# A change to a kernel

A Trainium2 kernel in raw Bass. Each change is traced through the code before it is run; then its result is given, and at the end why.

## The inputs

From the reference program:

~~~python
D_MODEL = 1024
BATCH = 1
SEQ = 1024
DEPTH = 2
SSD_HEADS = 8
SSD_HEAD_DIM = 64
SSD_GROUPS = 2
SSD_STATE = 128
SSD_CONV = 5
SSD_CHUNK = 128
SSD_INNER = SSD_HEADS * SSD_HEAD_DIM
SSD_XBC = SSD_INNER + 2 * SSD_GROUPS * SSD_STATE
GMLP_GROUPS = 4
GMLP_GROUP_DIM = 64
GMLP_WIDTH = GMLP_GROUPS * GMLP_GROUP_DIM
GMLP_CHUNK = 128
ATTN_HEADS = 4
ATTN_HEAD_DIM = 64
ATTN_WIDTH = ATTN_HEADS * ATTN_HEAD_DIM
ATTN_WINDOWS = (128, 512, 2048)
ATTN_DILATIONS = (1, 4, 16)
REL_BUCKETS = 32
REL_MAX_DISTANCE = 1024
MIX_WIDTH = SSD_INNER + GMLP_WIDTH + ATTN_WIDTH
IN_WIDTHS = (SSD_XBC, SSD_INNER, 2 * SSD_HEADS, GMLP_WIDTH, GMLP_WIDTH, ATTN_WIDTH, ATTN_WIDTH, ATTN_WIDTH)
IN_WIDTH = SSD_XBC + SSD_INNER + 2 * SSD_HEADS + 2 * GMLP_WIDTH + 3 * ATTN_WIDTH
FFN_DIM = 2816
FFN_CONV = 3
NORM_EPS = 1e-6
NEG_INF = -1e30
kernel_name = 'hybrid_ssd_gmlp_dilated_attn_encoder'
_drawn_inputs = setup_inputs
def setup_inputs(seed: int = 0) -> dict:
    key = jax.random.key(seed)
    ks = jax.random.split(key, 24)
    nrm = lambda k, shape, scale: jax.random.normal(k, shape, jnp.float32) * scale
    dt0 = jnp.exp(jax.random.uniform(ks[5], (DEPTH, 2, SSD_HEADS), jnp.float32,
                                     math.log(1e-3), math.log(1e-1)))
    return {
        'x': nrm(ks[0], (BATCH, SEQ, D_MODEL), 1.0),
        'mix_norm_gain': 1.0 + nrm(ks[1], (DEPTH, D_MODEL), 0.02),
        'w_in': nrm(ks[2], (DEPTH, D_MODEL, IN_WIDTH), D_MODEL ** -0.5),
        'ssd_conv_w': nrm(ks[3], (DEPTH, SSD_CONV, SSD_XBC), SSD_CONV ** -0.5),
        'ssd_conv_b': nrm(ks[4], (DEPTH, SSD_XBC), 0.02),
        'ssd_dt_bias': dt0 + jnp.log(-jnp.expm1(-dt0)),
        'ssd_a_log': jnp.log(jax.random.uniform(ks[6], (DEPTH, 2, SSD_HEADS), jnp.float32, 1.0, 16.0)),
        'ssd_d': 1.0 + nrm(ks[7], (DEPTH, SSD_HEADS), 0.02),
        'ssd_out_gain': 1.0 + nrm(ks[8], (DEPTH, SSD_INNER), 0.02),
        'gmlp_v_gain': 1.0 + nrm(ks[9], (DEPTH, GMLP_WIDTH), 0.02),
        'gmlp_w_s': nrm(ks[10], (DEPTH, GMLP_GROUPS, GMLP_CHUNK, GMLP_CHUNK), GMLP_CHUNK ** -0.5),
        'gmlp_b_s': 1.0 + nrm(ks[11], (DEPTH, GMLP_GROUPS, GMLP_CHUNK), 0.02),
        'attn_q_gain': 1.0 + nrm(ks[12], (DEPTH, ATTN_HEAD_DIM), 0.02),
        'attn_k_gain': 1.0 + nrm(ks[13], (DEPTH, ATTN_HEAD_DIM), 0.02),
        'rel_bias_table': nrm(ks[14], (REL_BUCKETS, ATTN_HEADS), 0.2),
        'w_out': nrm(ks[15], (DEPTH, MIX_WIDTH, D_MODEL), MIX_WIDTH ** -0.5),
        'ffn_norm_gain': 1.0 + nrm(ks[16], (DEPTH, D_MODEL), 0.02),
        'ffn_w_up': nrm(ks[17], (DEPTH, D_MODEL, 2 * FFN_DIM), D_MODEL ** -0.5),
        'ffn_conv_w': nrm(ks[18], (DEPTH, FFN_CONV, 2 * FFN_DIM), FFN_CONV ** -0.5),
        'ffn_conv_b': nrm(ks[19], (DEPTH, 2 * FFN_DIM), 0.02),
        'ffn_w_down': nrm(ks[20], (DEPTH, FFN_DIM, D_MODEL), FFN_DIM ** -0.5),
    }
def setup_inputs(seed=0):
    import zlib
    import numpy as np
    out = dict(_drawn_inputs(seed))
    spreads = {}
    factors = {'ssd_d': 7.777,
     'ssd_out_gain': 3.649,
     'gmlp_v_gain': 7.428,
     'gmlp_b_s': 7.479,
     'attn_q_gain': 8.0,
     'attn_k_gain': 8.0,
     'rel_bias_table': 4.821,
     'ffn_norm_gain': 3.344,
     'ffn_conv_b': 3.377}
    for name, (base, spread) in spreads.items():
        noise = np.random.default_rng([zlib.crc32(name.encode()), seed]).standard_normal(out[name].shape)
        drawn = base * np.exp(spread * noise) if base else spread * noise
        out[name] = __import__('jax').numpy.asarray(drawn.astype(out[name].dtype))
    for name, factor in factors.items():
        out[name] = (out[name] * factor).astype(out[name].dtype)
    return out
~~~

## The kernel

This version passes the check below. Parts that the changes do not touch are left out, as marked.

~~~python
import concourse.bass as bass
from concourse import mybir
from contextlib import ExitStack
import numpy as np
F32 = mybir.dt.float32
F32R = mybir.dt.float32r
ALU = mybir.AluOpType
ACT = mybir.ActivationFunctionType
AX = mybir.AxisListType
P = 128
DEPTH, SEQ, DM = 2, 1024, 1024
KT = DM // P
NT = SEQ // P
HALF = 512
HEADS, HD, GROUPS, STATE = 8, 64, 2, 128
INNER = HEADS * HD
XBC_T = (INNER + 2 * GROUPS * STATE) // P
CONV = 5
GG, GW = 4, 256
AH_, AD, AW = 4, 64, 256
FFN = 2816
FT = FFN // P
UC = 256
NG = FFN // UC
XBC_U = XBC_T * P // UC
QKV_U, TOK_U = 3, 4
# ... lines 27 to 29 left out
SLOTS = 2
EPS = 1e-6
NBUCK = 32
STEPS = NT * AH_
A_XBC = QKV_U * NT
A_TOK = A_XBC + 2 * XBC_T
A_UP = A_TOK + TOK_U * NT
A_FILLS = A_UP + 8 * NG
A_BANK = ([0, 1, 2, 5, 3, 4, 6, 0] + [(1, 2, 0)[i % 3] for i in range(2 * NT)]
          + [i % 2 for i in range(2 * XBC_T + TOK_U * NT)])
B_FILLS = 4 * OUT_U + 16 * NG
BF = 2 * KT
W_ORDER = [(dt, th) for dt in range(4) for th in range(2)] + [(dt, th) for th in range(2) for dt in range(4, KT)]
T_ORDER = [(dt, th) for th in range(2) for dt in range(KT)]
# ... lines 44 to 47 left out
    for i, (_, th) in enumerate(norm_order(n)):
        if th in seen:
# ... lines 50 to 70 left out
        self.eng, self.sem, self.per = eng, sem, per_pass
# ... lines 72 to 79 left out
def trunk(nc, xT, wst, params, consts, onehot, lnrow, table, outT):
    xspill = nc.dram_tensor("xspill", (P, KT, SEQ), F32, kind="Internal").ap()
    xbc_d = nc.dram_tensor("xbc_d", (NT, P, XBC_T, P), F32, kind="Internal").ap()
# ... lines 83 to 87 left out
    with ExitStack() as ctx:
        top = [-(-nc.sbuf_base // 32) * 32]
        def place(name, shape, at=None, dt=F32):
            size = 4 * int(np.prod(shape[1:]))
            if at is None:
                at = top[0]
                top[0] += -(-size // 32) * 32
            return nc.alloc_sbuf_tensor_at(name, shape, dt, offset=at)
        RAW = place("RAW", [P, 2, 1024])
        WH = place("WH", [P, SLOTS, 2048], dt=F32R)
# ... lines 98 to 115 stand in the diff
        EA = place("EA", [P, 16])
        VSS = place("VSS", [P, NT])
        VR = place("VR", [P, NT])
        YSS = place("YSS", [P, NT, 2])
# ... lines 120 to 125 stand in the diff
        QGN = place("QGN", [P, 1])
        ident, tri_f, tri_b, ones = (CST[:, i * P:(i + 1) * P] for i in range(4))
# ... lines 128 to 134 left out
        x_at = top[0]
        top[0] += KT * SEQ * 4
        X = place("X", [P, KT, SEQ], x_at)
# ... lines 138 to 143 stand in the diff
        SQ = place("SQ", [P, 4, HALF], u_at + 24576)
        HF = place("HF", [P, 4, HALF], u_at + 32768)
        ROW = place("ROW", [AH_, 2 * SEQ], u_at + 40992)
# ... lines 147 to 164 stand in the diff
        JUNK = place("JUNK", [P, GROUPS, 256], u_at + 16384)
# ... lines 166 to 172 stand in the diff
        CVG = place("CVG", [P, 2, SEQ], u_at + 24608)
        CVV = place("CVV", [P, 2, SEQ], u_at + 32800)
# ... lines 175 to 193 left out
        PS = ctx.enter_context(nc.psum_tensor("PS", [P, 8, HALF], F32))
        def sem(name):
            return ctx.enter_context(nc.semaphore(name))
# ... lines 197 to 201 left out
        a_full, a_free, b_full, b_free = sem("a_full"), sem("a_free"), sem("b_full"), sem("b_free")
# ... lines 203 to 207 left out
        wdt_ready, pad_zero = sem("wdt_ready"), sem("pad_zero")
# ... lines 209 to 212 left out
        gv_done, vinv_ready, vr_ready, v_step = sem("gv_done"), sem("vinv_ready"), sem("vr_ready"), sem("v_step")
        dtf_full, dtf_ready = sem("dtf_full"), sem("dtf_ready")
# ... lines 215 to 221 stand in the diff
            sem("ra_t_full"), sem("ra_bst"), sem("ra_xw"), sem("ra_s_full"), sem("ra_done"), sem("ra_step"))
        ast_ready, t_full, bst_ready, xs_ready = sem("ast_ready"), sem("t_full"), sem("bst_ready"), sem("xs_ready")
# ... lines 224 to 229 left out
        qsq_ready, qinv_ready, st_done = sem("qsq_ready"), sem("qinv_ready"), sem("st_done")
        qr_ready, qn_ready, qt_full, qt_ready, q_step = (
# ... lines 232 to 237 stand in the diff
        yn_ready, yt_full, yh_ready, yl_ready = sem("yn_ready"), sem("yt_full"), sem("yh_ready"), sem("yl_ready")
# ... lines 239 to 241 left out
        def settle(eng):
            eng.sem_inc(settled, 1)
        def bank(b, n=1):
            return PS[:, b, :] if n == 1 else PS[:, b:b + n, :].rearrange("p a b -> p (a b)")
        def half(th):
            return slice(th * HALF, (th + 1) * HALF)
        def own(h):
# ... lines 249 to 254 stand in the diff
                def unit(u):
                    for hf in range(2):
                        sp.wait_ge(w_ready, (l * UNITS + u) * 2 + hf + 1)
                        sp.dma_start(RAW[:, hf, :], wst[l * UNITS + u, hf]).then_inc(raw_full[hf], 16)
                if last - first == 1:
# ... lines 260 to 264 left out
            sp.dma_start(CST[:], consts[:, :]).then_inc(cst_in, 16)
            for i in range(4):
                k, th = slice(i % 2 * 4, i % 2 * 4 + 4), i // 2
                sp.dma_start(X[:, k, half(th)], xT[:, k, half(th)]).then_inc(x_in[i], 16)
            def toe(l, j):
                i, h = divmod(j, AH_)
                if j < 2:
                    sp.wait_ge(qt_full, l * 4 + 2)
                else:
                    sp.wait_ge(lg_ready, l * STEPS + j - 1)
# ... lines 275 to 277 left out
            def gates(l, c):
                sp.wait_ge(zg_used, l * NT + c + 1)
                sp.dma_start(ZG[:, c % 2], tok_d[0:4, :, c, :].rearrange("u p n -> p u n")
                             ).then_inc(zg_full[c % 2], 16)
            for l in range(DEPTH):
                if l == 0:
                    weights(l, 0, 4)
                    sp.wait_ge(row_sb, 1)
                    sp.dma_start(row_d[:, :], ROW[:]).then_inc(row_out, 16)
                    sp.wait_ge(row_out, 16)
# ... lines 288 to 291 left out
                    sp.wait_ge(toe_out, 16 * AH_)
# ... lines 293 to 301 left out
                for par in range(2):
                    sp.wait_ge(xbc_out[par], (l + 1) * 16 * (XBC_T // 2))
# ... lines 304 to 312 stand in the diff
                            settle(sp)
                        sp.wait_ge(av_done, (l + 1) * STEPS)
# ... lines 315 to 321 stand in the diff
                sp.wait_ge(yn_ready, (l + 1) * NT)
                sp.wait_ge(yt_full, 2 + (l + 1) * NT)
                sp.dma_start(X[:], xspill[:, :, :]).then_inc(x_back, 16)
                weights(l, 14, UNITS)
            sp.wait_ge(b_free, BF + 4 + DEPTH * B_FILLS)
            sp.dma_start(outT[:, :, :], X[:]).then_inc(y_out, 16)
            sp.wait_ge(y_out, 16)
        @block.gpsimd
        def _(pool):
            pool.sem_inc(w_ready, 2)
            with pool.Fori(0, DEPTH * UNITS // SLOTS) as r:
                for s in range(SLOTS):
                    for hf in range(2):
                        n = (r * SLOTS + s) * 2 + hf
                        pool.wait_ge(raw_full[hf], 16 * (r * SLOTS + s + 1))
                        if hf == 0:
                            pool.wait_ge(w_used, r * SLOTS + s + 1)
# ... lines 339 to 342 left out
                        nc.gpsimd.tensor_tensor(WL[:, s, hf * 1024:(hf + 1) * 1024], RAW[:, hf, :],
                                                hi.bitcast(F32), ALU.subtract).then_inc(w_ready, 1)
        @block.tensor
        def _(pe):
# ... lines 347 to 400 left out
            def tokens_part(s, t, k, b, release=False):
                tok, cols = slice(t * P, (t + 1) * P), slice(k * UC, (k + 1) * UC)
# ... lines 403 to 444 left out
            for l in range(DEPTH):
                a0, b0 = l * A_FILLS, l * B_FILLS
# ... lines 447 to 500 left out
                for f in range(2 * XBC_T):
                    if f in between:
                        between[f]()
                    u, (ct, th) = QKV_U + f // 4, divmod(f % 4, 2)
                    if f % 4 == 0:
                        unit_ready(l, u)
                    bank_ready(a0, A_XBC + f)
                    columns_tile(u, u % SLOTS, ct, th, A_BANK[A_XBC + f], f % 4 == 0).then_inc(a_full, 1)
# ... lines 509 to 520 stand in the diff
                    pe.wait_ge(pr_ready, sb + j + 1)
                    if sb + j:
                        pe.wait_ge(pta_ready, sb + j)
                        pe.wait_ge(ptd_ready, sb + j)
                    for t in range(NT):
                        last = nc.tensor.transpose(PS[:, 4 + t // 4, (t % 4) * P:(t % 4 + 1) * P],
                                                   LG[:, j % 2, t * P:(t + 1) * P], ident)
# ... lines 528 to 542 stand in the diff
                scores(0)
                for j in range(STEPS):
# ... lines 545 to 547 left out
                    tokens_tile(a0, A_TOK + j, u, t)
                    if j + 1 < STEPS:
                        scores(j + 1)
# ... lines 551 to 565 stand in the diff
                    pe.wait_ge(ra_bst, n + 1)
                    pe.wait_ge(ra_xw, n + 1)
                    if not first:
                        pe.wait_ge(ra_done, n)
                    for g in range(GROUPS):
                        last = nc.tensor.matmul(PS[:, 2 + 3 * par, g * 256:(g + 1) * 256],
# ... lines 572 to 589 stand in the diff
                    ra_state(i - 1, 1 - par)
# ... lines 591 to 593 left out
                def chunk_turn(i2, par):
# ... lines 595 to 615 left out
                def chunk(i2, par, end):
# ... lines 617 to 620 left out
                    for d in range(2):
                        for g in range(GROUPS):
                            cols = slice(g * 256, (g + 1) * 256)
# ... lines 624 to 635 left out
                    pe.sem_inc(xbs_used, 1)
# ... lines 637 to 639 left out
                    for g in range(GROUPS):
                        last = nc.tensor.matmul(PS[:, 7, g * 256:(g + 1) * 256], BC[:, 0, g, :],
# ... lines 642 to 648 stand in the diff
                        sums(n + 1, 1)
                    pe.wait_ge(xs_ready, n + 1)
                    pe.wait_ge(chunk_done, 1 + n)
                    for g in range(GROUPS):
                        pe.wait_ge(w_masked, 2 + n * 2 + g + 1)
                        for h in range(4):
                            e = g * 4 + h
# ... lines 656 to 662 stand in the diff
                for c in range(NT):
                    chunk(c // 2, c % 2, c == NT - 1)
                pe.wait_ge(yz_ready, 2 + (l + 1) * NT)
                for c in range(NT):
                    n, par = l * NT + c, c % 2
                    pe.wait_ge(yl_ready, 1 + n)
                    for k in (4, 5, 6, 7, 0, 1, 2, 3):
# ... lines 670 to 676 stand in the diff
                n = 2 * l + 1
                for i, (dt, th) in enumerate(W_ORDER):
                    u, ct = divmod(dt, 2)
                    s = (IN_U + u) % SLOTS
# ... lines 681 to 687 left out
                def up(g, unit, s, part):
                    columns_unit(l, unit, s, a0 + A_UP + g * 8 + part * 4, True)
                def down(g, unit, s, spread=False):
                    unit_ready(l, unit)
                    pe.wait_ge(act_ready, 1 + (l * NG + g) * 2 + 2)
                    n0 = b0 + 4 * OUT_U + g * 16
                    for i, (dt, th) in enumerate(T_ORDER):
                        if spread and i == 10:
                            norm_spread(2 * l + 2, 0)
                        if spread and i == 13:
                            norm_back(2 * l + 2, 0)
                        tok = half(th)
                        pe.wait_ge(b_free, BF + n0 + i + 1)
                        for k in range(2):
                            last = mm3(bank(4 + i % 4), wtile(s, k * 1024 + dt * P),
                                       (AHI[:, k, tok], ALO[:, k, tok]), k == 0, k == 1,
                                       w_used if i == k == 0 else None)
                        last.then_inc(b_full, 1)
# ... lines 706 to 718 stand in the diff
            A = nc.scalar.activation
            def squares(n, b_value, first, end):
                for i in range(first, end):
# ... lines 722 to 732 left out
                    A(to, X[:, dt, half(th)], ACT.Square).then_inc(sq_ready, 1)
            def root(n, th):
                act.wait_ge(inv_ready, 2 * n + th + 1)
                A(IR[:, th], MS[:, th], ACT.Sqrt).then_inc(rs_ready, 1)
            def high_norm(n, th, first, end):
                for k in range(first, end):
                    i = (2 * n + th) * KT + k
                    act.wait_ge(hf_ready, i + 1)
# ... lines 741 to 747 stand in the diff
                high_norm(0, 0, 0, 4)
# ... lines 749 to 787 left out
            for l in range(DEPTH):
                a0, b0 = l * A_FILLS, l * B_FILLS
# ... lines 790 to 827 left out
                def tap(ti):
# ... lines 829 to 833 left out
                    act.wait_ge(a_free, 4 + a0 + A_XBC + 2 * ti + 2)
                    if ti >= 2:
                        act.wait_ge(xbc_out[ti % 2], 16 * (l * (XBC_T // 2) + ti // 2))
# ... lines 837 to 839 left out
                def silu_out(ti):
                    act.wait_ge(conv_done, l * XBC_T + ti + 1)
                    A(CV[:, ti % 2, :], CV[:, ti % 2, :], ACT.Silu).then_inc(silu_done, 1)
                    act.wait_ge(silu_done, l * XBC_T + ti + 1)
                    act.dma_start(xbc_d[:, :, ti, :].rearrange("c p n -> p c n"),
                                  CV[:, ti % 2, :].rearrange("p (c n) -> p c n", c=NT)).then_inc(xbc_out[ti % 2], 16)
                def softplus():
# ... lines 847 to 850 left out
                    A(SPL[:], SPL[:], ACT.Ln, bias=1.0).then_inc(sp_ready, 1)
                def decays():
                    act.wait_ge(acs_ready, l + 1)
                    A(LDT[:], U[:], ACT.Ln)
                    A(EACS[:], ACS[:], ACT.Exp)
                    A(CDEC[:], CDEC[:], ACT.Exp)
                    step.then(A(DEC[:], DEC[:], ACT.Exp))
# ... lines 858 to 863 stand in the diff
                act.wait_ge(dtf_full, l + 1)
                A(DTF[:], PS[0:32, 2:4, :].rearrange("p a b -> p (a b)"), ACT.Copy).then_inc(dtf_ready, 1)
# ... lines 866 to 880 left out
                sb = l * STEPS
                def exps(j):
                    i, h = divmod(j, AH_)
                    act.wait_ge(lg_ready, sb + j + 1)
                    A(LG[:, j % 2, :], LG[:, j % 2, :], ACT.Exp, scale=-1.0, bias=MN[:, h:h + 1],
# ... lines 886 to 894 stand in the diff
                        if q < 2:
                            act.wait_ge(xbc_out[q], 16 * (l + 1) * (XBC_T // 2))
                        else:
                            act.wait_ge(tok_out[q % 2], 16 * (l * 4 + q // 2))
                    act.wait_ge(a_full, a0 + A_TOK + j + 1)
                    A(ST[:, q % 2, t, :], PS[:, A_BANK[A_TOK + j], 0:UC], ACT.Copy).then_inc(a_free, 1)
                def gate(q):
                    act.wait_ge(a_free, 4 + a0 + A_TOK + 4 * q + 4)
                    A(ST[:, q % 2], ST[:, q % 2], ACT.Silu if q < 4 else ACT.Gelu_apprx_tanh).then_inc(st_done, 1)
# ... lines 904 to 906 left out
                    if q >= 6:
                        for t in range(4):
# ... lines 909 to 911 left out
                            A(GSQ[:], ST[:, q % 2, t, :], ACT.Square, accum_out=VSS[:, n:n + 1]).then_inc(gv_done, 1)
# ... lines 913 to 921 stand in the diff
                        gate(j // 4)
                for i in range(NT):
                    n, par = l * NT + i, i % 2
                    act.wait_ge(ra_t_full, n + 1)
                    A(BSTA[:, par, :], PS[:, 1 + 3 * par, 0:GROUPS * STATE], ACT.Copy).then_inc(ra_bst, 1)
                    if i == 3:
                        act.wait_ge(vinv_ready, l + 1)
                        A(VR[:], VSS[:], ACT.Sqrt).then_inc(vr_ready, 1)
# ... lines 930 to 938 left out
                for c in range(NT):
                    n, par = l * NT + c, c % 2
                    act.wait_ge(ab_full, 1 + n * 4)
                    A(AST[:], DTA[:, c, :], ACT.Copy).then_inc(ast_ready, 1)
                    act.wait_ge(t_full, n + 1)
                    act.wait_ge(yz_ready, n + 1)
                    A(XS[:, par], bank(0), ACT.Copy).then_inc(xs_ready, 1)
# ... lines 946 to 971 left out
                with act.Fori(0, NG) as g:
                    n = l * NG + g
                    af = a0 + A_UP + g * 8
                    def take(x):
                        part, ct = divmod(x, 2)
                        act.wait_ge(f_conv, 1 + n * 4 + max(x - 1, 0))
                        for th in range(2):
                            f = 2 * x + th
                            act.wait_ge(a_full, af + f + 1)
                            A(FPAD[:, x % 2, 1 + th * HALF:1 + (th + 1) * HALF], bank(f % 4), ACT.Copy
                              ).then_inc(a_free, 1)
                        act.wait_ge(a_free, 4 + af + 2 * x + 2)
                        if part:
                            act.wait_ge(act_ready, 1 + n * 2)
                        at = PAR["ffn_conv"][0] + (part * FT + ct) * 4
                        A((CVG, CVV)[part][:, ct, :], FPAD[:, x % 2, 1:1 + SEQ], ACT.Identity,
                          scale=PARM[:, bass.ds(g * 8 + at + 1, 1)], bias=PARM[:, bass.ds(g * 8 + at + 3, 1)]
                          ).then_inc(f_tap, 1)
# ... lines 990 to 1006 left out
        def _(dve):
            TT, STT, TS = nc.vector.tensor_tensor, nc.vector.scalar_tensor_tensor, nc.vector.tensor_scalar
# ... lines 1009 to 1098 left out
            dve.sem_inc(xbs_used, 2)
            dve.sem_inc(zg_used, 2)
            for l in range(DEPTH):
                a0, b0 = l * A_FILLS, l * B_FILLS
                if l == 0:
                    first_norm()
                    dve.sem_inc(b_free, BF)
# ... lines 1106 to 1124 stand in the diff
                        h = f % 2 * 2 + x
                        dve.wait_ge(qh_ready, l * 2 * AH_ + 2 * f + x + 1)
                        STT(lo[own(h), h // 2, :], bank(6, 2)[own(h)], gain[own(h)],
                            hi[own(h), h, :].bitcast(F32), ALU.mult, ALU.subtract).then_inc(qt_ready, 1)
                step = Steps(dve, q_step, 4)
                step.begin(l)
                for m in range(2):
                    dve.wait_ge(qsq_ready, l * 2 + m + 1)
                    step.then(nc.vector.reduce_sum(QSS[:, m], JUNK8[:].rearrange("p t (h e) -> p (t h) e", e=AD), AX.X))
# ... lines 1134 to 1145 stand in the diff
                cstep.begin(l)
                def conv5(ti):
                    dve.wait_ge(tap_done, l * XBC_T + ti + 1)
                    for n, j in enumerate((0, 1, 3, 4)):
                        ins = STT(CV[:, ti % 2, :], PAD[:, ti % 2, j:j + SEQ],
# ... lines 1151 to 1160 left out
                TT(U[:], U[:], raw[:, :, 16:32], ALU.add).then_inc(u_ready, 1)
# ... lines 1162 to 1175 left out
                TT(DEC[:], tot, ACS[:], ALU.subtract).then_inc(acs_ready, 1)
# ... lines 1177 to 1180 left out
                TT(NACS[:], LDT[:], ACS[:], ALU.subtract).then_inc(ldt_ready, 1)
                for ti in range(3, XBC_T - 1):
                    conv5(ti)
                sb = l * STEPS
                def logits(j):
                    h = j % AH_
                    dve.wait_ge(s_full, sb + j + 1)
                    dve.wait_ge(toe_full[j % 2], 16 * (l * (STEPS // 2) + j // 2 + 1))
                    if j >= 2:
                        dve.wait_ge(pt_full, sb + j - 1)
                    else:
                        dve.wait_ge(conv_done, (l + 1) * XBC_T - 1 + j)
                    settle(dve)
                    nc.vector.tensor_tensor_reduce(
                        out=LG[:, j % 2, :], in0=bank(2, 2), in1=TOE[:, j % 2, :],
# ... lines 1196 to 1233 stand in the diff
                    dve.wait_ge(gv_done, (l + 1) * NT)
                    step.then(TS(VSS[:], VSS[:], 1.0 / GW, EPS, ALU.mult, ALU.add))
# ... lines 1236 to 1317 left out
                def normalise(c):
# ... lines 1319 to 1321 left out
                    for g in range(GROUPS):
                        cols = slice(g * 256, (g + 1) * 256)
# ... lines 1324 to 1326 left out
                def low_part(c):
                    dve.wait_ge(yh_ready, 1 + l * NT + c + 1)
                    cols = slice(c * P, (c + 1) * P)
                    TT(HL[:, :, cols], bank(2 * (c % 2), 2).rearrange("p (k n) -> p k n", k=KT),
                       HH[:, :, cols].bitcast(F32), ALU.subtract).then_inc(yl_ready, 1)
# ... lines 1332 to 1339 left out
                def add(i, n0, order=T_ORDER):
# ... lines 1341 to 1343 left out
                    TT(x, bank(4 + i % 4), x, ALU.add).then_inc(b_free, 1)
                dve.wait_ge(x_back, 16 * (l + 1))
                ffn_norm(2 * l + 1, lambda i: add(i, b0, W_ORDER))
                dve.wait_ge(h_ready, (2 * l + 2) * 2 * KT)
                for x in range(2):
# ... lines 1349 to 1355 stand in the diff
                    n = l * NG + g
# ... lines 1357 to 1412 left out
def weight_stream(w_in, w_out, w_up, w_down):
    def cols(w, a):
        return w[:, a:a + UC].reshape(2, 4, P, UC).transpose(0, 2, 1, 3).reshape(2, P, 1024)
    def rows(w, a):
# ... lines 1417 to 1420 left out
        after = dt0 + 16
# ... lines 1422 to 1463 left out
        par=parameters(i), consts=chip_constants(), onehot=onehot, lnrow=lnrow, table=i["rel_bias_table"])
# ... lines 1465 to 1472 left out
~~~

## The check

Each version is built for the chip and then run in the instruction-level simulator with its race detector on. The run must end, and the outputs must be finite and agree with the reference within bounds. A version can fail by a data race, a semaphore race, a deadlock, NaN or inf, wrong values, a read of memory that it has not written, or a refusal by the build. The simulator fills memory that was never written with NaN and refuses most reads of bytes that still belong to an earlier tile.

## Change 1, to the kernel above

~~~diff
--- before.py
+++ after.py
@@ -98,18 +98,20 @@
         WL = place("WL", [P, SLOTS, 2048], dt=F32R)
         PARM = place("PARM", [P, NPAR])
         CST = place("CST", [P, 4 * P])
-        GSQ = place("GSQ", [P, UC], top[0])
+        QSL = place("QSL", [P, AH_, P], top[0], F32R)
         WD = place("WD", [P, KT, 32], dt=F32R)
         U = place("U", [P, NT, 16])
+        LDT = place("LDT", [P, NT, 16])
+        VS = place("VS", [P, P], top[0])
+        DT = place("DT", [P, NT, 16])
+        GSQ = place("GSQ", [P, UC], top[0])
+        ACS = place("ACS", [P, NT, 16])
+        DEC = place("DEC", [P, NT, 16])
         MN = place("MN", [P, AH_], top[0])
         RSUM = place("RSUM", [P, 2, AH_], top[0] + 32)
         RC = place("RC", [P, AH_], top[0] + 64)
         SPL = place("SPL", [P, NT, 16])
-        LDT = place("LDT", [P, NT, 16])
-        DT = place("DT", [P, NT, 16])
         DTA = place("DTA", [P, NT, 16])
-        ACS = place("ACS", [P, NT, 16])
-        DEC = place("DEC", [P, NT, 16])
         EACS = place("EACS", [P, NT, 16])
         CDEC = place("CDEC", [P, NT, 16])
         WST = place("WST", [P, NT, 16])
@@ -120,6 +122,7 @@
         YR = place("YR", [P, NT, 2])
         MS = place("MS", [P, 2, 4], top[0])
         IR = place("IR", [P, 2, 4], top[0] + 32)
+        FOLD = place("FOLD", [P, AD], top[0])
         QSS = place("QSS", [P, 2, NT * AH_])
         TAB = place("TAB", [NBUCK, AH_], top[0])
         NACS = place("NACS", [P, NT, 16])
@@ -138,6 +141,7 @@
         KX = place("KX", [P, AH_, SEQ], x_at, F32R)
         QH = place("QH", [P, AH_, SEQ], x_at + 4 * AH_ * SEQ, F32R)
         YT = place("YT", [P, NT, INNER + GW], x_at)
+        YA = place("YA", [P, 2, SEQ], x_at + 4 * NT * (INNER + GW))
         u_at = top[0]
         assert u_at + 57376 <= nc.sbuf_top, (u_at + 57376, nc.sbuf_top)
         ACC = place("ACC", [P, SEQ], u_at + 16384)
@@ -147,18 +151,17 @@
         OH = place("OH", [NBUCK, 2 * SEQ], u_at + 49184)
         KN = place("KN", [P, NT, AW], u_at)
         QN = place("QN", [P, NT, AW], u_at + 8192)
-        V = place("V", [P, NT, AW], u_at + 16384)
-        JUNK8 = place("JUNK8", [P, NT, AW], u_at + 24576)
-        QL = place("QL", [P, 2, SEQ], u_at + 24576, F32R)
+        VX = place("VX", [P, NT, AH_, 2 * AD], u_at + 16384, F32R)
+        JUNK8 = place("JUNK8", [P, NT, AW], u_at + 32768)
         PAD = place("PAD", [P, 2, SEQ + 4], u_at + 32768)
         CV = place("CV", [P, 2, SEQ], u_at + 40992)
         DTF = place("DTF", [32, SEQ], u_at + 40992 + 4096)
         KL = place("KL", [P, 2, SEQ], u_at + 49184, F32R)
+        QL = place("QL", [P, 2, SEQ], u_at + 49184, F32R)
         TOE = place("TOE", [P, 2, SEQ], u_at)
-        PT = place("PT", [P, 2, NT, P], u_at + 8192)
+        PTX = place("PTX", [P, 2, NT, P], u_at + 8192, F32R)
         LG = place("LG", [P, 2, SEQ], u_at + 32768)
         ST = place("ST", [P, 2, 4, UC], u_at + 40992)
-        YA = place("YA", [P, NT, AW], u_at + 49184)
         SEG1 = place("SEG1", [P, 4, 4, P], u_at)
         YN = place("YN", [P, 2, INNER], u_at)
         ZG = place("ZG", [P, 2, 4, UC], u_at + 8192)
@@ -166,7 +169,8 @@
         IDR = place("IDR", [P, P], u_at + 18432, F32R)
         FAR = place("FAR", [P, 2, P], u_at + 18944, F32R)
         AST = place("AST", [P, 16], u_at + 19968)
-        XBS = place("XBS", [P, 2, XBC_T, P], u_at + 24576)
+        XBS = place("XBS", [P, 2, XBC_T, P], u_at + 49184)
+        XBR = place("XBR", [P, 2, XBC_T, P], u_at)
         AHI = place("AHI", [P, 2, SEQ], u_at, F32R)
         ALO = place("ALO", [P, 2, SEQ], u_at + 8192, F32R)
         FPAD = place("FPAD", [P, 2, SEQ + 2], u_at + 16384)
@@ -215,7 +219,7 @@
         dt_full, u_ready, sp_ready, dta_ready = sem("dt_full"), sem("u_ready"), sem("sp_ready"), sem("dta_ready")
         acs_full, acs_ready, dec_ready, wst_ready = sem("acs_full"), sem("acs_ready"), sem("dec_ready"), sem("wst_ready")
         sp_step, dt_step = sem("sp_step"), sem("dt_step")
-        xbs_full = [sem("xbs_full0"), sem("xbs_full1")]
+        xbs_full = [sem(f"xbs_full{i}") for i in range(4)]
         zg_full = [sem("zg_full0"), sem("zg_full1")]
         xbs_used, zg_used = sem("xbs_used"), sem("zg_used")
         ra_t_full, ra_bst, ra_xw, ra_s_full, ra_done, ra_step = (
@@ -232,6 +236,7 @@
             sem("qr_ready"), sem("qn_ready"), sem("qt_full"), sem("qt_ready"), sem("q_step"))
         toe_full = [sem("toe_full0"), sem("toe_full1")]
         qh_ready, kx_in, qx_in = sem("qh_ready"), sem("kx_in"), sem("qx_in")
+        vh_ready, qs_ready, vo_ready, fold_done = sem("vh_ready"), sem("qs_ready"), sem("vo_ready"), sem("fold_done")
         s_full, lg_ready, pr_ready = sem("s_full"), sem("lg_ready"), sem("pr_ready")
         pt_full, pta_ready, ptd_ready, av_done = sem("pt_full"), sem("pta_ready"), sem("ptd_ready"), sem("av_done")
         att_done, att_step = sem("att_done"), sem("att_step")
@@ -249,6 +254,8 @@
             return slice(AD * (h % 2), AD * (h % 2) + AD)
         def per_head(t, w=HD):
             return t.unsqueeze(2).to_broadcast((P, t.shape[1], w))
+        def back(i):
+            return XBS[:, i % 4] if i % 4 < 2 else XBR[:, i % 2]
         @block.sync
         def _(sp):
             def weights(l, first, last):
@@ -304,9 +311,12 @@
                     settle(sp)
                 sp.wait_ge(s_full, (l + 1) * STEPS)
                 for i in range(NT):
-                    sp.wait_ge(xbs_used, l * 2 * NT + i + 1)
-                    sp.dma_start(XBS[:, i % 2], xbc_d[NT - 1 - i]).then_inc(xbs_full[i % 2], 16)
-                    if i == 3:
+                    if i == 2:
+                        sp.wait_ge(lg_ready, (l + 1) * STEPS)
+                    if i >= 4:
+                        sp.wait_ge(xbs_used, l * 2 * NT + i - 3)
+                    sp.dma_start(back(i), xbc_d[NT - 1 - i]).then_inc(xbs_full[i % 4], 16)
+                    if i == 5:
                         weights(l, 13, 14)
                         for par in range(2):
                             sp.wait_ge(tok_out[par], (l + 1) * 16 * 4)
@@ -315,7 +325,7 @@
                         for c in range(2):
                             gates(l, c)
                 for c in range(NT):
-                    sp.wait_ge(xbs_used, l * 2 * NT + NT + c + 1)
+                    sp.wait_ge(xbs_used, l * 2 * NT + (NT - 1 + c if c >= 2 else 5 + c))
                     sp.dma_start(XBS[:, c % 2], xbc_d[c]).then_inc(xbs_full[c % 2], 16)
                     if c >= 2:
                         gates(l, c)
@@ -509,12 +519,13 @@
                 sb = l * STEPS
                 def scores(j):
                     i, h = divmod(j, AH_)
-                    rows, cols = own(h), slice(i * P, (i + 1) * P)
+                    cols = slice(i * P, (i + 1) * P)
                     if j:
                         pe.wait_ge(lg_ready, sb + j)
+                    pe.wait_ge(qs_ready, sb + j + 1)
                     for th in range(2):
                         nc.tensor.matmul(bank(2 + th), QH[:, h, cols], KX[:, h, half(th)], start=True, stop=False)
-                        last = nc.tensor.matmul(bank(2 + th), QL[rows, h // 2, cols], KX[rows, h, half(th)],
+                        last = nc.tensor.matmul(bank(2 + th), QSL[:, h, :], KX[:, h, half(th)],
                                                 start=False, stop=True)
                     last.then_inc(s_full, 1)
                 def turn(j):
@@ -528,15 +539,21 @@
                     last.then_inc(pt_full, 1)
                 def values(j):
                     i, h = divmod(j, AH_)
-                    if h == 0 and i >= 2:
-                        pe.wait_ge(att_done, l * NT + i - 1)
                     pe.wait_ge(pta_ready, sb + j + 1)
                     pe.wait_ge(ptd_ready, sb + j + 1)
+                    if sb + j:
+                        pe.wait_ge(vo_ready, sb + j)
                     for t in range(NT):
-                        last = nc.tensor.matmul(PS[:, 6 + i % 2, h * AD:(h + 1) * AD], PT[:, j % 2, t, :],
-                                                V[:, t, h * AD:(h + 1) * AD],
+                        last = nc.tensor.matmul(PS[:, 6, 0:2 * P], VX[:, t, h, :], PTX[:, :, t, :],
                                                 start=(t == 0), stop=(t == NT - 1))
                     last.then_inc(av_done, 1)
+                def fold_head(j):
+                    i, h = divmod(j, AH_)
+                    if h == 0 and l * NT + i:
+                        pe.wait_ge(att_done, l * NT + i)
+                    pe.wait_ge(vo_ready, sb + j + 1)
+                    nc.tensor.matmul(PS[:, 7, h * AD:(h + 1) * AD], VS[:], FOLD[:], start=True, stop=True
+                                     ).then_inc(fold_done, 1)
                 pe.wait_ge(qt_ready, (l + 1) * 2 * AH_)
                 pe.wait_ge(kx_in, 32 * (l + 1))
                 pe.wait_ge(qx_in, 32 * (l + 1))
@@ -551,15 +568,14 @@
                     turn(j)
                     if j:
                         values(j - 1)
+                    if j >= 2:
+                        fold_head(j - 2)
                 pe.wait_ge(a_full, a0 + A_UP)
                 pe.sem_inc(w_used, 1)
-                values(STEPS - 1)
-                pe.wait_ge(a_free, 4 + a0 + A_UP)
-                pe.wait_ge(lg_ready, sb + STEPS)
                 def ra_turn(i, par):
                     for j in range(6):
                         last = nc.tensor.transpose(PS[:, 3 * par + j // 4, (j % 4) * P:(j % 4 + 1) * P],
-                                                   XBS[:, par, j, :], ident)
+                                                   back(i)[:, j, :], ident)
                     last.then_inc(ra_t_full, 1)
                 def ra_state(i, par, first=False):
                     n = l * NT + i
@@ -572,18 +588,25 @@
                                                 BSTA[:, par, g * P:(g + 1) * P],
                                                 XWA[:, par, g * 256:(g + 1) * 256], start=True, stop=True)
                     last.then_inc(ra_s_full, 1)
-                pe.wait_ge(xbs_full[0], 16 * (l * NT + 1))
+                def tile_in(i):
+                    pe.wait_ge(xbs_full[i % 4], 16 * (l * (6 if i % 4 < 2 else 2) + i // 4 + 1))
+                pe.wait_ge(a_free, 4 + a0 + A_UP)
+                pe.wait_ge(lg_ready, sb + STEPS)
+                tile_in(0)
                 ra_turn(0, 0)
+                values(STEPS - 1)
+                fold_head(STEPS - 2)
                 pe.wait_ge(ra_t_full, l * NT + 1)
                 pe.sem_inc(xbs_used, 1)
-                pe.wait_ge(xbs_full[1], 16 * (l * NT + 1))
+                tile_in(1)
                 ra_turn(1, 1)
+                fold_head(STEPS - 1)
                 ra_state(0, 0, first=True)
                 pe.wait_ge(ra_t_full, l * NT + 2)
                 pe.sem_inc(xbs_used, 1)
                 for i in range(2, NT):
                     par = i % 2
-                    pe.wait_ge(xbs_full[par], 16 * (l * NT + i // 2 + 1))
+                    tile_in(i)
                     ra_turn(i, par)
                     pe.wait_ge(ra_t_full, l * NT + i + 1)
                     pe.sem_inc(xbs_used, 1)
@@ -642,7 +665,7 @@
                                                 XW[:, g * 256:(g + 1) * 256], start=True, stop=True)
                     last.then_inc(sf_full, 1)
                     if not end:
-                        pe.wait_ge(xbs_full[1 - par], 16 * (l * NT + NT // 2 + i2 + par + 1))
+                        pe.wait_ge(xbs_full[1 - par], 16 * (l * 6 + 2 + i2 + par + 1))
                         pe.wait_ge(bst_ready, n + 1)
                         chunk_turn(i2, 1 - par)
                         sums(n + 1, 0)
@@ -656,7 +679,7 @@
                             last = nc.tensor.matmul(PS[:, 4, e * HD:(e + 1) * HD], SEG[par][:, 2 * g, h, :],
                                                     XS[:, par, e * HD:(e + 1) * HD], start=True, stop=True)
                     last.then_inc(yd_full, 1)
-                pe.wait_ge(xbs_full[0], 16 * (l * NT + NT // 2 + 1))
+                pe.wait_ge(xbs_full[0], 16 * (l * 6 + 2 + 1))
                 chunk_turn(0, 0)
                 sums(l * NT, 0)
                 sums(l * NT, 1)
@@ -670,7 +693,7 @@
                         if k == 0:
                             pe.wait_ge(yn_ready, n + 1)
                         cols = slice(k * P, (k + 1) * P)
-                        tile = YN[:, par, cols] if k < 4 else YT[:, c, cols] if k < 6 else YA[:, c, (k - 6) * P:(k - 5) * P]
+                        tile = YN[:, par, cols] if k < 4 else YT[:, c, cols] if k < 6 else YA[:, k - 6, c * P:(c + 1) * P]
                         last = nc.tensor.transpose(PS[:, 2 * par + k // 4, (k % 4) * P:(k % 4 + 1) * P], tile, ident)
                     last.then_inc(yt_full, 1)
                 pe.wait_ge(yl_ready, 2 + (l + 1) * NT)
@@ -706,13 +729,11 @@
                 f0 = IN_U + OUT_U
                 first_unit(l, f0, f0 % SLOTS, a0 + A_UP, 2 * l + 1)
                 up(0, f0 + 1, (f0 + 1) % SLOTS, 1)
-                settle(pe)
-                with pe.Fori(0, NG // 2) as gi:
-                    for odd in range(2):
-                        g, first = gi * 2 + (1 + odd), f0 + 2 + odd * 3
-                        up(g, gi * 6 + first, first % SLOTS, 0)
-                        down(g - 1, gi * 6 + (first + 1), (first + 1) % SLOTS)
-                        up(g, gi * 6 + (first + 2), first % SLOTS, 1)
+                for g in range(1, NG):
+                    u = f0 + 3 * g - 1
+                    up(g, u, u % SLOTS, 0)
+                    down(g - 1, u + 1, (u + 1) % SLOTS)
+                    up(g, u + 2, u % SLOTS, 1)
                 down(NG - 1, UNITS - 1, (UNITS - 1) % SLOTS, l + 1 < DEPTH)
         @block.scalar
         def _(act):
@@ -741,7 +762,12 @@
                     A(HH[:, k, half(th)], HF[:, i % 4, :], ACT.Copy).then_inc(hh_ready, 1)
             def token_out(l, f):
                 act.wait_ge(a_full, l * A_FILLS + f + 1)
-                A((KN, QN, V)[f // NT][:, f % NT, :], PS[:, A_BANK[f], 0:AW], ACT.Copy).then_inc(a_free, 1)
+                m, t = divmod(f, NT)
+                if m < 2:
+                    A((KN, QN)[m][:, t, :], PS[:, A_BANK[f], 0:AW], ACT.Copy).then_inc(a_free, 1)
+                else:
+                    A(VX[:, t, :, 0:AD], PS[:, A_BANK[f], 0:AW].rearrange("p (h e) -> p h e", h=AH_), ACT.Copy
+                      ).then_inc(vh_ready, 1)
             def first_norm():
                 squares(0, 0, 0, 8)
                 root(0, 0)
@@ -858,6 +884,7 @@
                     act.sem_inc(dec_ready, 1)
                 step = Steps(act, sp_step, 3)
                 step.begin(l)
+                act.wait_ge(a_free, 4 + a0 + A_XBC)
                 keys_low()
                 heads_high(2)
                 act.wait_ge(row_out, 16)
@@ -886,9 +913,9 @@
                       accum_out=RSUM[:, i % 2, h:h + 1]).then_inc(pr_ready, 1)
                 def evac(j):
                     act.wait_ge(pt_full, sb + j + 1)
-                    if j >= 2:
-                        act.wait_ge(av_done, sb + j - 1)
-                    A(PT[:, j % 2, 0:4, :].rearrange("p a b -> p (a b)"), bank(4), ACT.Copy).then_inc(pta_ready, 1)
+                    if j:
+                        act.wait_ge(av_done, sb + j)
+                    A(PTX[:, 0].rearrange("p a b -> p (a b)"), bank(4, 2), ACT.Copy).then_inc(pta_ready, 1)
                 def dense_out(j):
                     q, t = divmod(j, 4)
                     if t == 0:
@@ -913,9 +940,9 @@
                 exps(0)
                 for j in range(STEPS):
                     dense_out(j)
-                    evac(j)
                     if j + 1 < STEPS:
                         exps(j + 1)
+                    evac(j)
                     if j == 0:
                         silu_out(7)
                     if j % 4 == 3:
@@ -1106,19 +1133,18 @@
                 dve.wait_ge(h_ready, (2 * l + 1) * 2 * KT)
                 w_dt = par_("w_dt").rearrange("p (k e) -> p k e", k=KT)
                 nc.vector.tensor_copy(WD[:, :, 0:16], w_dt).then_inc(pad_zero, 1)
-                dve.wait_ge(pad_zero, 5 * l + 1)
+                dve.wait_ge(pad_zero, 6 * l + 1)
                 TT(WD[:, :, 16:32], w_dt, WD[:, :, 0:16].bitcast(F32), ALU.subtract).then_inc(wdt_ready, 1)
                 TS(QGN[:], par_("q_gain"), -(AD ** -0.5), None, ALU.mult)
-                for x in range(2):
-                    nc.vector.memset(PAD[:, x, 0:2], 0.0)
-                    last = nc.vector.memset(PAD[:, x, SEQ + 2:SEQ + 4], 0.0)
-                last.then_inc(pad_zero, 1)
-                dve.wait_ge(pad_zero, 5 * l + 2)
                 if l == 0:
                     dve.wait_ge(row_ps, 1)
                     dve.wait_ge(oh_in, 48)
                     STT(ROW[:], PS[0:AH_, 4:8, :].rearrange("p a b -> p (a b)"), -1.0, ROW[:], ALU.mult, ALU.add
                         ).then_inc(row_sb, 1)
+                def value_low(t):
+                    dve.wait_ge(vh_ready, l * NT + t + 1)
+                    TT(VX[:, t, :, AD:2 * AD], PS[:, A_BANK[2 * NT + t], 0:AW].rearrange("p (h e) -> p h e", h=AH_),
+                       VX[:, t, :, 0:AD].bitcast(F32), ALU.subtract).then_inc(a_free, 1)
                 def heads_low(f):
                     lo, hi, gain = ((KL, KX, par_("k_gain")), (QL, QH, QGN))[f // 2]
                     for x in range(2):
@@ -1134,12 +1160,24 @@
                     step.then(TS(QSS[:, m], QSS[:, m], 1.0 / AD, EPS, ALU.mult, ALU.add))
                     nc.vector.reciprocal(QSS[:, m], QSS[:, m]).then_inc(qinv_ready, 1)
                     if m:
+                        value_low(0)
                         heads_low(0)
+                        for t in range(1, 4):
+                            value_low(t)
                     dve.wait_ge(qr_ready, l * 2 + m + 1)
                     q = (KN, QN)[m][:].rearrange("p t (h e) -> p (t h) e", e=AD)
                     TT(q, q, QSS[:, m].unsqueeze(2).to_broadcast((P, NT * AH_, AD)), ALU.mult).then_inc(qn_ready, 1)
                 step.end()
+                value_low(4)
                 heads_low(1)
+                for t in range(5, NT):
+                    value_low(t)
+                for x in range(2):
+                    nc.vector.memset(PAD[:, x, 0:2], 0.0)
+                    last = nc.vector.memset(PAD[:, x, SEQ + 2:SEQ + 4], 0.0)
+                last.then_inc(pad_zero, 1)
+                dve.wait_ge(pad_zero, 6 * l + 2)
+                dve.wait_ge(kx_in, 32 * (l + 1))
                 heads_low(2)
                 heads_low(3)
                 cstep = Steps(dve, conv_step, 3 * XBC_T)
@@ -1196,38 +1234,55 @@
                         scale=1.0, scalar=3e38, op0=ALU.add, op1=ALU.min,
                         accum_out=MN[:, h:h + 1]).then_inc(lg_ready, 1)
                 def evac(j):
-                    dve.wait_ge(pt_full, sb + j + 1)
-                    if j >= 2:
-                        dve.wait_ge(av_done, sb + j - 1)
-                    nc.vector.tensor_copy(PT[:, j % 2, 4:8, :].rearrange("p a b -> p (a b)"), bank(5)
-                                          ).then_inc(ptd_ready, 1)
+                    dve.wait_ge(pta_ready, sb + j + 1)
+                    TT(PTX[:, 1].rearrange("p a b -> p (a b)"), bank(4, 2),
+                       PTX[:, 0].rearrange("p a b -> p (a b)").bitcast(F32), ALU.subtract).then_inc(ptd_ready, 1)
+                def low_query(j):
+                    i, h = divmod(j, AH_)
+                    nc.vector.tensor_copy(QSL[own(h), h, :], QL[own(h), h // 2, i * P:(i + 1) * P]
+                                          ).then_inc(qs_ready, 1)
+                def summed(j):
+                    dve.wait_ge(av_done, sb + j + 1)
+                    if sb + j:
+                        dve.wait_ge(fold_done, sb + j)
+                    TT(VS[:], PS[:, 6, 0:P], PS[:, 6, P:2 * P], ALU.add).then_inc(vo_ready, 1)
                 def take(i):
                     n = l * NT + i
                     step.begin(n)
-                    dve.wait_ge(av_done, (n + 1) * AH_)
+                    dve.wait_ge(fold_done, (n + 1) * AH_)
                     if n:
                         dve.wait_ge(att_done, n)
                     step.then(nc.vector.reciprocal(RC[:], RSUM[:, i % 2]))
                     step.end()
-                    TT(YA[:, i, :].rearrange("p (h e) -> p h e", h=AH_),
-                       PS[:, 6 + i % 2, 0:AW].rearrange("p (h e) -> p h e", h=AH_), per_head(RC[:]), ALU.mult
+                    TT(YA[:, :, i * P:(i + 1) * P].rearrange("p f (x e) -> p f x e", x=2),
+                       PS[:, 7, 0:AW].rearrange("p (f x e) -> p f x e", f=2, x=2),
+                       RC[:].rearrange("p (f x) -> p f x", f=2).unsqueeze(3).to_broadcast((P, 2, 2, AD)), ALU.mult
                        ).then_inc(att_done, 1)
+                TT(FOLD[:], ident[:, 0:AD], ident[:, AD:2 * AD], ALU.add)
+                nc.vector.memset(QSL[:].bitcast(F32), 0.0).then_inc(pad_zero, 1)
+                dve.wait_ge(pad_zero, 6 * l + 3)
+                for j in range(AH_):
+                    low_query(j)
                 logits(0)
                 conv5(7)
                 cstep.end()
-                dve.wait_ge(kx_in, 32 * (l + 1))
                 step = Steps(dve, att_step, 1)
                 for j in range(STEPS):
                     if j + 1 < STEPS:
                         logits(j + 1)
+                    if j + AH_ < STEPS:
+                        low_query(j + AH_)
+                    if j:
+                        summed(j - 1)
+                    if j >= 5 and (j - 2) % AH_ == 3:
+                        take((j - 2) // AH_)
                     evac(j)
-                    if j and j % AH_ == 0:
-                        take(j // AH_ - 1)
+                summed(STEPS - 1)
                 dve.wait_ge(a_free, 4 + a0 + A_UP)
                 nc.vector.memset(BW[:, NT, :], 0.0).then_inc(pad_zero, 1)
                 nc.vector.memset(CURF[:], 0.0).then_inc(pad_zero, 1)
                 take(NT - 1)
-                dve.wait_ge(pad_zero, 5 * l + 4)
+                dve.wait_ge(pad_zero, 6 * l + 5)
                 def gate_sums():
                     step = Steps(dve, v_step, 1)
                     step.begin(l)
@@ -1349,7 +1404,7 @@
                     nc.vector.memset(FPAD[:, x, 0:1], 0.0)
                     last = nc.vector.memset(FPAD[:, x, SEQ + 1:SEQ + 2], 0.0)
                 last.then_inc(pad_zero, 1)
-                dve.wait_ge(pad_zero, 5 * l + 5)
+                dve.wait_ge(pad_zero, 6 * l + 6)
                 step = Steps(dve, f_step, 6)
                 def conv(g, x):
                     part, ct = divmod(x, 2)
~~~

### Trace

1. Hunks in order.
- Placement: QSL over WD/U/LDT, VS over DT, GSQ over ACS/DEC, FOLD over QSS, YA at the X tail. V becomes VX and PT becomes PTX (hi/lo). JUNK8 moves to +32768, QL onto KL, XBS to +49184, and XBR is new at +0.
- Semaphores: `xbs_full` grows to four; vh_ready, qs_ready, vo_ready and fold_done are new; `back(i)` picks XBS or XBR.
- sync: new waits for the backward tile loads and the chunk loads.
- tensor: scores use QSL; values write bank 6; fold_head writes bank 7; `values(STEPS - 1)` moves after `ra_turn(0, 0)`; `tile_in`; YA indexing; the FFN `Fori` is unrolled.
- scalar: V goes to VX; a wait on a_free is added; evac copies banks 4-5; exps precedes evac.
- vector: value_low, later PAD memsets, low_query, summed, take; pad_zero goes from 5 to 6 per layer.

2. Sizes of the aliases. QSL is 4*128*4 = 2048 B against WD 1024 + U 512 + LDT 512 = 2048. VS is 512 B, exactly DT. GSQ is 1024 B, exactly ACS + DEC. FOLD is 256 B, exactly QSS. VX is 8*4*128*4 = 16384 B, ending at u+32768. XBS is 2*8*128*4 = 8192 B, ending at 57376, the asserted bound. These fit. Whether ACS, DEC, DT or LDT are read after attention lies in left-out lines.

3. QL on KL: can `heads_low(2)` overwrite KL before its copy into KX? `dve.wait_ge(kx_in, 32 * (l + 1))` stands just before it. XBS later lands on QL. The sync queue waits for `s_full` at all STEPS, every scores(j) waited for `qs_ready`, and so all QL reads are over.

4. JUNK8 against PAD: the PAD memsets now follow the m = 1 reduction on the same engine. ACT waits for `4 + a0 + A_XBC` frees, the last eight of which come from value_low on DVE after that reduction. That also separates the two engines' a_free increments: DVE's first needs vh_ready, which follows ACT's sixteen.

5. YA over QH: take(i) writes columns i*P of f = 0, 1, the bytes of QH heads 2 and 3 at columns i*P. It waits for fold_done (i+1)*4, so scores of that i are done, and later scores read other columns. The transpose reads `YA[:, k - 6, c*P:...]`, which matches the write.

6. Values arithmetic: VX as stationary has M = 128 (hi 64, lo 64), and PTX[:, :, t, :] gives 2 x 128 columns, all in bank 6. VS sums the two column halves, and FOLD sums partitions e and e+64. PTX is single-buffered; ACT waits for av_done sb+j before rewriting it. Bank 6 waits for vo_ready and VS for fold_done; the counts fit for j = 0, 1 and 31.

7. pad_zero: per layer the increments are WD, PAD, QSL, BW, CURF and FPAD, six in all; the waits at 1, 2, 3, 5 and 6 agree.

8. xbs_full counts. Slot 0 per layer gets tiles 0 and 4 and chunks 0, 2, 4, 6, so 6; slots 2 and 3 get 2 each. tile_in(4) waits for 16*(l*6+2). The chunk wait `l * 6 + 2 + i2 + par + 1` for chunk 1 (i2 = 0, par = 0) is 3 on sem 1, correct.

9. xbs_used. What is its value at each load? Before the layer loop stands `dve.sem_inc(xbs_used, 2)`, and no hunk touches it; the hunk offsets around it are both 27, so it remains. PE adds one after each backward tile and one per chunk, 16 per layer. After backward tile i has been read, the value is 2 + 16l + i + 1.
The old load waited for `l * 2 * NT + i + 1`, with slots two apart: tile i-2 read gives 2 + (i-2) + 1 = i + 1. It matched.
The new load reuses the slot of tile i-4, whose reading gives 2 + (i-4) + 1 = i - 1. The new line waits for `l * 2 * NT + i - 3`, two too low.

10. By hand, l = 0. i = 0, 1: no xbs_used wait, loads into XBS[0] and XBS[1]. i = 2: waits for lg_ready 32, load into XBR[0]. i = 3: XBR[1]. i = 4: waits for xbs_used >= 1, already met by the initial 2; the load rewrites XBS[:, 0]. `ra_turn(0, 0)` reads XBS[:, 0] only after PE's own waits for a_free, lg_ready and tile_in(0). i = 5: waits for >= 2, also met at once, and rewrites XBS[:, 1] before `ra_turn(1, 1)`, which sits behind values(31) and its waits. i = 6: >= 3 means tile 0 read, yet it overwrites tile 2.

11. Does something else order load 4 after ra_turn(0)? The sync queue's only other wait is lg_ready 32, a DVE increment ahead of that turn. PE's turn has no edge back to sync ahead of load 4 except xbs_used. Nor does sync wait for load 0's completion; the Trainium skill's DMA page says two DMAs, even from one queue, are not ordered without a wait on the first's semaphore. So load 4 is unordered with load 0's write and with the transposes' reads of XBS[:, 0].

12. The chunk loads share the shift. c = 0 waits for 5, which is tile 2 read, while XBS[0] holds tile 4 until the value is 7. c = 2 waits for 9 where chunk 0 read gives 11. In layer 1, i = 4 waits for 17 against a starting value of 18. All are short by the initial two.

13. A side effect: loads 0 and 4 both raise xbs_full[0], so PE's wait at 16 can be met by a mixture. It is the same missing order, seen on the semaphore. No hang comes from it, since every wait is lower than it should be.

14. Another place: ACT writes BSTA on ra_t_full, which no longer implies values(31) is done. BSTA's address is left out, so nothing is concluded.

15. Weighing: the unrolled FFN loop gives the same unit numbers (g = 1: f0+2, f0+3, f0+4). The xbs_used shortfall is certain on every run. The forecast is a data race on XBS between the early reload of tile 4 or 5 and the first loads and transposes; a semaphore race on xbs_full is the runner-up label, wrong values the third.

Verdict before the run: it fails with a data race (chance of passing: 4 in 100).

### Result

The version was refused by the build.

~~~text
AssertionError: tensor_tensor: in0 and in1 cannot both be in PSUM; an instruction reads at most one non-scalar input from PSUM (copy one to SBUF first)
  line 1524, in kernel: trunk(nc, *aps, out)
  line 1033, in trunk: @block.vector
  line 1276, in _: summed(j - 1)
  line 1248, in summed: TT(VS[:], PS[:, 6, 0:P], PS[:, 6, P:2 * P], ALU.add).then_inc(vo_ready, 1)
~~~

## Trying a fix

The message gives lines 1276 and 1248: `summed(j - 1)` issues `TT(VS[:], PS[:, 6, 0:P], PS[:, 6, P:2 * P], ALU.add)`. Both tensor inputs lie in PSUM bank 6; a Vector instruction takes one. The change introduced this line with `summed`. The repair must add the halves through one PSUM operand: a `reduce_sum` over a view of P columns by 2 does so, with no intermediate tile and no new wait. Of the other printed additions, `value_low`, `evac` and `take` pair PSUM with SBUF. Separately, steps 9 to 12 hold: the new `xbs_used` counts are exact from 0. Load 4 waits for 1, tile 0 read; chunk 0 for 5, tile 4 read; chunk 2 for 9, chunk 0 read. Removing the starting increment of 2 mends all of them at one place, since loads 0 and 1 no longer wait on that semaphore.

~~~diff
--- before.py
+++ after.py
@@ -1124,5 +1124,4 @@
                 scale_on(n, 1, 0, KT + 1)
             dve.sem_inc(b_free, 4)
-            dve.sem_inc(xbs_used, 2)
             dve.sem_inc(zg_used, 2)
             for l in range(DEPTH):
@@ -1246,5 +1245,6 @@
                     if sb + j:
                         dve.wait_ge(fold_done, sb + j)
-                    TT(VS[:], PS[:, 6, 0:P], PS[:, 6, P:2 * P], ALU.add).then_inc(vo_ready, 1)
+                    nc.vector.reduce_sum(VS[:], PS[:, 6, 0:2 * P].rearrange("p (s n) -> p n s", s=2), AX.X
+                                         ).then_inc(vo_ready, 1)
                 def take(i):
                     n = l * NT + i
~~~

The reduction has one PSUM input and keeps the waits on `av_done` and `fold_done`, so the build should pass that line. Without the starting 2, each reload follows the last read of its slot, and `xbs_full` cannot mix two loads. The remaining risk is what the refusal hid: aliases whose users stand in left-out lines, above all `BSTA`, which ACT may now write before `values(STEPS - 1)`, and the first build of `take`. These weigh heavily. Chance of passing: 50 in 100.

The patched version passed the check.

The run confirms the single-PSUM-input sum and, together with it, the zero start of `xbs_used`; neither was tested alone, and the version was not run on a chip. Both faults are cured, and no overlap that is safe is given up. "Steps 9 to 12 hold" needs a correction: step 11's "only other wait is lg_ready" omits `sp.wait_ge(s_full, (l + 1) * STEPS)`. The `BSTA` risk was a guess at left-out lines, and the check reported nothing there.

## Why change 1 failed

The rule is in the message and in the Trainium skill's PSUM page: a VectorE instruction takes at most one tensor input from PSUM. Before the change no such sum was needed. `values` accumulated one product per head in bank 6 or 7, and `take` multiplied that PSUM operand by `RC`, which lies in SBUF. The split of `PTX` into high and low parts left two column halves to add.

On a chip. The build refuses this version, so no program exists and nothing reaches a chip.

The trace in hindsight. Step 6 went wrong. It says "VS sums the two column halves" and checks only that the semaphore counts fit; it takes the operands of the `TT` as legal. The printed `PS = ctx.enter_context(nc.psum_tensor("PS", [P, 8, HALF], F32))` and the `TT` alias were enough to see the refusal.

The shortfall of steps 9 to 12 recounts correctly. The patched version starts `xbs_used` at 0, which makes the change's thresholds exact, so it does not have that fault. The race itself was never run: the failing version was not simulated. Step 15 nevertheless ranked it first, although a refusal by the build comes before any race.

Step 11 calls lg_ready the sync queue's only other wait. `sp.wait_ge(s_full, (l + 1) * STEPS)` also stands before the loop; it too can be met before `ra_turn(0, 0)`, so the conclusion holds.

To carry over. When a change adds a VectorE instruction with two tensor inputs, or moves an input of one, check the memory of every input before any semaphore count: at most one non-scalar input may be in PSUM. A second non-scalar input in PSUM stops the build and so ranks ahead of any race found in the same version.
